# Fused mLSTM, window attention and gated-MLP block with projections and norm

A Trainium2 kernel in Tile, and a series of changes to it. Each change is traced through the code, then its result is given.

The main loop walks 26 input-projection groups and 8 output-projection groups in 16 steps of two 128-row blocks each, issuing three F32R matmuls per block and quarter from high and low splits of weights and activations. Each group ends with four evacuations from PSUM, and the gates, heads, attention and gated MLP run as Python generators that `tick` resumes between matmuls according to modelled engine clocks. `tc.manual_schedule()` keeps each engine in traced order, and Tile supplies the semaphores for the reads and writes as they were traced. Counters in `free` and flags in `st` make sure that a slot's release or a block's write is traced before the code that needs it. The branch results in `yb` are split into `xh` and `xl` for the output projection, after which `yb` is reloaded with the residual.

## The inputs

The reference program's inputs, by name, type and shape:

~~~text
x_prompt: float32 [1, 256, 4096]
x_sample: float32 [8, 1, 4096]
cache_win_k: float32 [1, 8, 128, 4, 128]
cache_win_v: float32 [1, 8, 128, 4, 128]
state_mlstm_C: float32 [1, 8, 6, 128, 256]
state_mlstm_n: float32 [1, 8, 6, 128]
state_mlstm_m: float32 [1, 8, 6]
norm_gain: float32 [1, 4096]
w_in: float32 [1, 4096, 13324]
b_if: float32 [1, 2, 6]
attn_sinks: float32 [1, 12]
m_head_gain: float32 [1, 1536]
c_ln_gain: float32 [1, 1024]
c_ln_bias: float32 [1, 1024]
c_w_s: float32 [1, 8, 128, 128]
c_b_s: float32 [1, 8, 128]
w_out: float32 [1, 4096, 4096]
final_gain: float32 [4096]
~~~

## The kernel

This version passes the check below. Parts that the changes do not touch are left out, as marked.

~~~python
import math
from collections import deque
import numpy as np
import concourse.bass as bass
import concourse.tile as tile
from concourse import mybir
F32 = mybir.dt.float32
F32R = mybir.dt.float32r
AF = mybir.ActivationFunctionType
ALU = mybir.AluOpType
AX = mybir.AxisListType
PSUM = bass.MemoryType.PSUM
DRAM = bass.MemoryType.DRAM
P = 128
D = 4096
KT = D // P
TP = 256
TS = 8
T = TP + TS
AH, AKV = 12, 4
MH, DK, DV = 6, 128, 256
CG = 8
EPS = 1e-6
ISQ = 128.0 ** -0.5
NEG = -1.0e30
SLOPES = [2.0 ** (-8.0 * (h + 1) / AH) for h in range(AH)]
O_AQ, O_AK, O_AV, O_AZ = 0, 1536, 2048, 2560
O_MQ, O_MK, O_MV, O_MI, O_MF, O_MO, O_MZ = 4096, 4864, 5632, 7168, 7174, 7180, 8716
O_CU, O_CV, O_CZ = 10252, 11276, 12300
S_M, S_A, S_C = 0, 12, 24
def _groups():
    gr = []
    for o, tag in ((O_MO, "mo"), (O_MZ, "mz")):
        for i in range(3):
            gr.append([(tag, 4 * i + j, o + P * (4 * i + j)) for j in range(4)])
    for h in range(MH):
        gr.append([("mq", h, O_MQ + P * h), ("mk", h, O_MK + P * h),
                   ("mv", (h, 0), O_MV + 2 * P * h), ("mv", (h, 1), O_MV + 2 * P * h + P)])
    for i in range(3):
        gr.append([("az", 4 * i + j, O_AZ + P * (4 * i + j)) for j in range(4)])
    for i in range(2):
        gr.append([("ak", 2 * i, O_AK + P * 2 * i), ("av", 2 * i, O_AV + P * 2 * i),
                   ("ak", 2 * i + 1, O_AK + P * (2 * i + 1)), ("av", 2 * i + 1, O_AV + P * (2 * i + 1))])
    for i in range(3):
        gr.append([("aq", 4 * i + j, O_AQ + P * (4 * i + j)) for j in range(4)])
    for o, tag in ((O_CZ, "cz"), (O_CU, "cu"), (O_CV, "cv")):
        for i in range(2):
            gr.append([(tag, 4 * i + j, o + P * (4 * i + j)) for j in range(4)])
    return gr
GROUPS = _groups()
TABLES = {AF.Exp: "exp", AF.Sqrt: "sqrt", AF.Sigmoid: "sig", AF.Gelu: "gelu", AF.Ln: "ln"}
NG = len(GROUPS)
NGO = 8
G_GATE = 2
KK = 2
NMX = 3
LAG = 2.5
NCH = KT // KK
SM = {}
def _small_cols():
    off = 0
    for name, n in (("ng", 32), ("fg", 32), ("mhg", 12), ("cg", 8), ("cb", 8), ("slope", 1),
                    ("sinkc", 1), ("sinkr", 12), ("bi", 1), ("bf", 1), ("m0", 8),
                    ("id", 128), ("base", 384), ("bases", 128)):
        SM[name] = (off, n)
        off += n
    return off
NSM = _small_cols()
def body(tc, xt, wi, wg, wo, sm, kc, vc, c0, wst, w00, bs, cgain, cbias,
# ... lines 70 to 72 left out
    with ExitStack() as ctx:
        cp = ctx.enter_context(tc.tile_pool(name="const", bufs=1))
        wp = ctx.enter_context(tc.tile_pool(name="wp", bufs=3))
        bp = ctx.enter_context(tc.tile_pool(name="bp", bufs=2))
        hp = ctx.enter_context(tc.tile_pool(name="hp", bufs=1))
        dp = ctx.enter_context(tc.tile_pool(name="dp", bufs=1, space=DRAM))
        pm = ctx.enter_context(tc.tile_pool(name="pm", bufs=8 - 1 - NMX, space=PSUM))
        px = ctx.enter_context(tc.tile_pool(name="px", bufs=NMX, space=PSUM))
        pn = ctx.enter_context(tc.tile_pool(name="pn", bufs=1, space=PSUM))
        ctx.enter_context(tc.manual_schedule())
        class Phase:
            def __init__(self):
                self.n, self.cm = 0, None
            def switch(self):
                self.close()
                self.cm = tc.tile_pool(name=f"ph{self.n}", bufs=1)
                self.pool = self.cm.__enter__()
                self.n += 1
            def close(self):
                if self.cm is not None:
                    self.cm.__exit__(None, None, None)
                    self.cm = None
            def tile(self, *a, **k):
                return self.pool.tile(*a, **k)
        ph = Phase()
        ph.switch()
        xh = cp.tile([P, KT, T], F32R, name="xh")
        xl = cp.tile([P, KT, T], F32R, name="xl")
        yb = cp.tile([P, KT, T], F32, name="yb")
        sms = cp.tile([P, NSM], F32, name="sms")
        ones = cp.tile([P, P], F32, name="ones")
        epsc = cp.tile([P, 1], F32, name="epsc")
        epsc2 = cp.tile([P, 1], F32, name="epsc2")
        rstd = cp.tile([P, T], F32, name="rstd")
        acc = cp.tile([P, KK, T], F32, name="acc")
        def sc(name, i=0, n=None, rows=slice(None)):
            o, w = SM[name]
            return sms[rows, o + i:o + i + (1 if n is None else n)]
        ident = sms[:, SM["id"][0]:SM["id"][0] + P]
        base = sms[:, SM["base"][0]:SM["base"][0] + 384]
        bases = sms[:, SM["bases"][0]:SM["bases"][0] + P]
        def tr(out, in_):
            n = in_.shape[0]
            PE.transpose(out, in_, ident[:n, :n])
        def tt(eng, out, a, b, op):
            eng.tensor_tensor(out, a, b, op)
        clk = {"V": 0.0, "A": 0.0, "G": 0.0, "P": 0.0}
        cur = [None]
        table = [None]
        def size(ap):
            n = 1
            for d in ap.shape[1:]:
                n *= d
            return n
        class Eng:
            def __init__(self, eng, key, fixed, per):
                self.e, self.k, self.f, self.p = eng, key, fixed, per
            def __getattr__(self, name):
                fn = getattr(self.e, name)
                def call(*a, **k):
# ... lines 133 to 151 left out
                    if name == "activation":
                        ts = TABLES.get(a[2])
                        if ts and ts != table[0]:
                            table[0] = ts
                            cost += 1.28
                    r = cur[0]
                    t = max(clk[self.k], clk["P"], r[1] if r and self.k != "P" else 0.0) + cost
                    if self.k == "P":
                        t = clk["P"] + cost
                    clk[self.k] = t
                    if r:
                        r[1] = max(r[1], t + 0.13)
                    return fn(*a, **k)
                return call
        V = Eng(nc.vector, "V", 0.1, 0.00104)
        A = Eng(nc.scalar, "A", 0.25, 0.00083)
        G = Eng(nc.gpsimd, "G", 0.15, 0.00228)
        PE = Eng(nc.tensor, "P", 0.0, 0.0)
        DQ = nc.sync
        steps = [(g, c) for g in range(NG + NGO) for c in range(NCH)]
        wf_t, wh_t, wl_t = {}, {}, {}
        def load_w(n):
            if n >= len(steps):
                return
            g, c = steps[n]
            src = wi[g] if g < NG else wo[g - NG]
            t = wp.tile([P, KK, 512], F32, name="wf", bufs=3)
            for sl in ((slice(0, 1), slice(1, 2)) if n == 0 else (slice(0, KK),)):
                DQ.dma_start(t[:, sl], src[:, KK * c:KK * c + KK, :][:, sl])
            wf_t[n] = t
        def split_w(n):
            if n >= len(steps):
                return
            t = wf_t.pop(n)
            hi = wp.tile([P, KK, 512], F32R, name="wh")
            lo = wp.tile([P, KK, 512], F32R, name="wl")
            cur[0] = [None, clk["P"]]
            for sl in ((slice(0, 1), slice(1, 2)) if n == 0 else (slice(0, KK),)):
                A.activation(hi[:, sl], t[:, sl], AF.Copy)
                tt(V, lo[:, sl], t[:, sl], hi[:, sl].bitcast(F32), ALU.subtract)
            cur[0] = None
            wh_t[n], wl_t[n] = hi, lo
        def load_x(s):
            if s < NCH:
                nc.sync.dma_start(yb[:, KK * s:KK * s + KK, :], xt[:, KK * s:KK * s + KK, :])
        def split_x(s):
            if s >= NCH:
                return
            for k in range(KK * s, KK * s + KK):
                A.activation(xh[:, k], yb[:, k], AF.Copy, scale=sc("ng", k))
                V.scalar_tensor_tensor(xl[:, k], yb[:, k], sc("ng", k), xh[:, k].bitcast(F32),
                                       ALU.mult, ALU.subtract)
            sl = yb[:, KK * s:KK * s + KK, :]
            if s == 0:
                tt(G, acc, sl, sl, ALU.mult)
            else:
                q = ph.tile([P, KK, T], F32, name="sq2", tag="vt")
                tt(G, q, sl, sl, ALU.mult)
                tt(G, acc, acc, q, ALU.add)
        def rsqrt(out, x, scale, v, t):
            n = out.shape[0]
            A.activation(t, x, AF.Sqrt, scale=scale, bias=epsc[:n, 0:1])
            V.tensor_scalar(v, x, scale, EPS, ALU.mult, ALU.add)
            V.reciprocal(out, t)
            tt(V, t, out, out, ALU.mult)
            tt(V, t, t, v, ALU.mult)
            V.tensor_scalar(t, t, -0.5, 1.5, ALU.mult, ALU.add)
            tt(V, out, out, t, ALU.mult)
        def norm_factor(ps, parts):
            for i, a in enumerate(parts):
                PE.matmul(ps[:, :T], ones, a, start=(i == 0), stop=(i == len(parts) - 1))
            v = hp.tile([P, T], F32, name="es", bufs=2)
            t = hp.tile([P, T], F32, name="es", bufs=2)
            rsqrt(rstd, ps[:, :T], 1.0 / D, v, t)
        def split_y(i):
            A.activation(xh[:, i], yb[:, i], AF.Copy)
            tt(V, xl[:, i], yb[:, i], xh[:, i].bitcast(F32), ALU.subtract)
        gens = deque()
        MAXG = 2
        free = {"mx": NMX, "et": 4, "es": 2, "bias": 2, "pt": 1}
        def wait(tag, n=1):
            while free[tag] < n:
                yield
            free[tag] -= n
        def give(tag):
            free[tag] += 1
        def acq(n=1):
            yield from wait("mx", n)
            ts = [px.tile([P, 512], F32, name="mx") for _ in range(n)]
            return ts if n > 1 else ts[0]
        def rel(n=1):
            free["mx"] += n
        urgent = deque()
        def resume(q, r):
            r[1] = clk["P"]
            cur[0] = r
            try:
                d = next(r[0])
                r[1] += 0.3 + (d or 0.0)
            except StopIteration:
                q.remove(r)
            cur[0] = None
        def tick(force=False):
            for r in list(urgent):
                if force or r[1] <= clk["P"]:
                    resume(urgent, r)
            for r in list(gens)[:MAXG]:
                if force or (r[1] <= clk["P"] and max(clk["V"], clk["A"]) < clk["P"] + LAG):
                    resume(gens, r)
        def spawn(g, q=None):
            (gens if q is None else q).append([g, max(clk["P"], clk["V"], clk["A"]) + 0.3])
        def chain(*gs):
            for g in gs:
                yield from g
        st = {}
        def gate_prep():
            wgf = bp.tile([P, KT, 12], F32, name="wgf", tag="big")
            DQ.dma_start(wgf, wg)
            wgs = bp.tile([P, KT, 102], F32R, name="wgs", tag="big")
            G.memset(wgs.bitcast(F32), 0.0)
            yield 3.0
            for (o, i) in ((0, 0), (32, 6)):
                A.activation(wgs[:, :, o:o + 6], wgf[:, :, i:i + 6], AF.Copy)
                tt(V, wgs[:, :, 64 + o:70 + o], wgf[:, :, i:i + 6],
                   wgs[:, :, o:o + 6].bitcast(F32), ALU.subtract)
            st["wgs"] = wgs
        def gate_mm(c):
            if c == 0:
                st["gps"] = pn.tile([P, 512], F32, name="gps", tag="sn")
            ps, w = st["gps"], st["wgs"]
            for k in range(KK * c, KK * c + KK):
                PE.matmul(ps[:102, :T], w[:, k, :], xh[:, k], start=(k == 0), stop=False)
                PE.matmul(ps[:102, :T], w[:, k, :], xl[:, k], start=False, stop=(k == KT - 1))
        def gates():
            ps = st["gps"]
            R = bp.tile([MH, 14, T], F32, name="R", tag="big")
# ... lines 288 to 310 left out
            tt(V, gg[:, :TP], gi[:, :TP], aa[:, :TP], ALU.subtract)
            V.tensor_tensor_scan(cm[:, :TP], gg[:, :TP], gg[:, :TP], 0.0, ALU.max, ALU.max)
            yield
            tt(V, mt[:, :TP], aa[:, :TP], cm[:, :TP], ALU.add)
            tt(V, t0[:, TP:], gf[:, TP:], sc("m0", 0, 8, rows=slice(0, 6)), ALU.add)
            tt(V, mt[:, TP:], t0[:, TP:], gi[:, TP:], ALU.max)
            tt(V, t1[:, TP:], t0[:, TP:], mt[:, TP:], ALU.subtract)
            tt(V, t2[:, TP:], gi[:, TP:], mt[:, TP:], ALU.subtract)
            row = hp.tile([MH, TP + 2 * TS], F32, name="grow")
# ... lines 320 to 324 left out
            gd = dp.tile([MH, TP + 2 * TS], F32, name="gd")
            ed = dp.tile([MH, TS], F32, name="ed")
# ... lines 327 to 330 left out
            encol = cp.tile([P, 1], F32, name="encol")
# ... lines 332 to 341 left out
            gcol = cp.tile([P, 24], F32, name="gcol")
# ... lines 343 to 345 left out
        def head_loads(h):
            cb = bp.tile([P, 2 * TS, DV + 1], F32, name="cb", tag="big")
            while h >= 2 and ("done", h - 2) not in st:
                tick(True)
            def loads():
                for i in (0, 4):
                    DQ.dma_start(cb[:, i:i + 4], c0[h][:, i:i + 4])
                    yield 3.0
# ... lines 354 to 356 left out
            if h == 0:
                qp = ph.tile([P, MH, 2, 4, 32], F32, name="qp")
                G.memset(qp, 0.0)
                st["qp"] = qp
        def head(h):
# ... lines 362 to 365 left out
            bc = ph.tile([P, TP + 2 * TS], F32, name="bc", bufs=2)
# ... lines 367 to 376 left out
            tmp = ph.tile([P, 2, P], F32, name="tmp")
# ... lines 378 to 380 left out
            va = ph.tile([P, 2, DV + 1], F32, name="va")
# ... lines 382 to 387 left out
            E = ph.tile([P, 384], F32, name="E")
# ... lines 389 to 397 left out
            wsk = hp.tile([P, TS], F32, name="wsk", bufs=2)
            tt(V, wsk, k[:, TP:], bc[:, TP + TS:], ALU.mult)
            yield
            kws = ph.tile([P, 2, P], F32, name="kws")
# ... lines 402 to 405 left out
            vs = ph.tile([TS, DV], F32, name="vs")
# ... lines 407 to 415 left out
            r = hp.tile([P, 12], F32, name="r")
            junk = ph.tile([P, DV], F32, name="junk")
# ... lines 418 to 427 left out
            hn = ph.tile([P, 2, DV], F32, name="hn")
# ... lines 429 to 439 left out
            co = ph.tile([P, DV + 1], F32, name="co")
# ... lines 441 to 446 left out
        def head_s(h, cb, bc, wsk, vs):
            qp = st["qp"]
            vsd = dp.tile([1, TS, DV], F32, name="vsd", bufs=2)
# ... lines 450 to 463 left out
            if h == 0:
                st["sn"] = pn.tile([P, 512], F32, name="sn", tag="sn")
# ... lines 466 to 474 left out
        def head_sample_end():
            sn, encol = st["sn"], st["encol"]
            r = hp.tile([P, 12], F32, name="r")
            junk = ph.tile([P, DV], F32, name="junk")
# ... lines 479 to 485 left out
            hn = ph.tile([P, 2, DV], F32, name="hn")
# ... lines 487 to 500 left out
        def attn_kv(g):
            kT, vT, vtok = st["kT"], st["vT"], st["vtok"]
            ps = yield from acq()
            for b in range(2):
                tr(ps[:, P * b:P * b + P], vT[:, g, P * b:P * b + P])
            yield
            A.activation(vtok[:, g], ps[:, :256].rearrange("p (b d) -> p b d", b=2), AF.Copy)
            rel()
            DQ.dma_start(o_kv[0, :, g], kT[:, g, P:])
            DQ.dma_start(o_kv[1, :, g], vT[:, g, P:])
        def attn_head(h):
            q = st[("aq", h)]
            g = h // 3
            kT, vtok = st["kT"], st["vtok"]
            yield from wait("bias")
            bias = ph.tile([P, 384], F32, name="bias", bufs=2)
            A.activation(bias, base, AF.Copy, scale=SLOPES[h])
# ... lines 518 to 521 left out
            r = hp.tile([P, 8], F32, name="ar", bufs=2)
            for b, (lo, hi) in enumerate(((0, P), (P, 384))):
                V.tensor_tensor_reduce(out=bias[:, lo:hi], in0=bias[:, lo:hi], in1=sp[:, lo:hi], scale=1.0,
                                       scalar=sc("sinkr", h), op0=ALU.add, op1=ALU.max,
                                       accum_out=r[:, b:b + 1])
            rel()
            V.tensor_scalar(r[:, 0:2], r[:, 0:2], -1.0, None, ALU.mult)
            V.tensor_scalar(r[:, 2:4], r[:, 0:2], sc("sinkr", h), None, ALU.add)
            for b, (lo, hi) in enumerate(((0, P), (P, 384))):
                A.activation(bias[:, lo:hi], bias[:, lo:hi], AF.Exp, bias=r[:, b:b + 1],
                             accum_out=r[:, 4 + b:5 + b])
            A.activation(r[:, 2:4], r[:, 2:4], AF.Exp)
# ... lines 534 to 536 left out
            for b, (lo, hi) in enumerate(((0, P), (P, 384))):
                V.tensor_scalar(bias[:, lo:hi], bias[:, lo:hi], r[:, 6 + b:7 + b], None, ALU.mult)
            yield
            tp = yield from acq()
            for b in range(3):
                tr(tp[:, P * b:P * b + P], bias[:, P * b:P * b + P])
            give("bias")
            yield from wait("pt")
            pt = ph.tile([P, 384], F32, name="pt")
            A.activation(pt, tp[:, :384], AF.Copy)
            rel()
            yield
            op = yield from acq()
            PE.matmul(op[:, 0:TP], vtok[:, g, 0], pt[:, 0:256], start=True, stop=False)
            PE.matmul(op[:, P:TP], vtok[:, g, 1], pt[:, 256:384], start=False, stop=True)
            give("pt")
            yield
            ys = yb[:, S_A + h, :TP]
            tt(V, ys, ys, op[:, :TP], ALU.mult)
            rel()
        def attn_sample_loads():
            Kc = bp.tile([P, TS, AKV, P], F32, name="Kc", tag="big")
            Vc = bp.tile([P, TS, AKV, P], F32, name="Vc", tag="big")
            def loads():
                for dst, src in ((Kc, kc), (Vc, vc)):
                    for i in range(0, TS, 2):
                        DQ.dma_start(dst[:, i:i + 2], src[:, i:i + 2])
                        yield 4.0
            spawn(loads(), urgent)
            pad = ph.tile([P, TS, AKV, 32], F32, name="pad")
            prod = ph.tile([P, AKV, 32], F32, name="prod")
            G.memset(pad, 0.0)
            G.memset(prod, 0.0)
            st.update(Kc=Kc, Vc=Vc, pad=pad, prod=prod)
        def attn_sample():
            kT, vT, qs, Kc, Vc, pad, prod = [st[n] for n in ("kT", "vT", "qs", "Kc", "Vc", "pad", "prod")]
            for b in range(TS):
                V.tensor_copy(pad[:, b, :, 3 * b:3 * b + 3],
                              qs[:, :, b].rearrange("p (g j) -> p g j", j=3))
            for g in range(AKV):
                tt(V, prod[:, g, :24].rearrange("p (b j) -> p b j", j=3),
                   qs[:, 3 * g:3 * g + 3, :].rearrange("p j b -> p b j"),
                   kT[:, g, TP:].unsqueeze(2).broadcast_to([P, TS, 3]), ALU.mult)
            yield
            sp, sq = yield from acq(2)
            for b in range(TS):
                for g in range(AKV):
                    PE.matmul(sp[32 * g:32 * g + 32, :P], pad[:, b, g], Kc[:, b, g],
                              start=(b == 0), stop=(b == TS - 1), tile_position=(0, 32 * g))
            PE.matmul(sq[:, 0:1], prod.rearrange("p g q -> p (g q)"), ones[:, 0:1], start=True, stop=True)
            yield
            L = ph.tile([P, P + 1], F32, name="Ls")
            r = hp.tile([P, 12], F32, name="r")
            V.scalar_tensor_tensor(L[:, :P], bases, sc("slope"), sp[:, :P], ALU.mult, ALU.add)
            V.tensor_copy(L[:, P:], sq[:, 0:1])
            rel(2)
            V.tensor_reduce(r[:, 0:1], L, axis=AX.X, op=ALU.max)
            V.tensor_scalar(r[:, 0:1], r[:, 0:1], sc("sinkc"), -1.0, ALU.max, ALU.mult)
            A.activation(L, L, AF.Exp, bias=r[:, 0:1], accum_out=r[:, 1:2])
            A.activation(r[:, 2:3], sc("sinkc"), AF.Exp, bias=r[:, 0:1])
            G.memset(pad, 0.0)
            yield
            tt(V, r[:, 3:4], r[:, 1:2], r[:, 2:3], ALU.add)
            V.reciprocal(r[:, 3:4], r[:, 3:4])
            V.tensor_scalar(L, L, r[:, 3:4], None, ALU.mult)
            dg = ph.tile([P, P], F32, name="dg", tag="prod")
            V.tensor_scalar(dg, ident, L[:, P:P + 1], None, ALU.mult)
            yield
            tp = yield from acq()
            tr(tp[:, :P], L[:, :P])
            PE.matmul(tp[:, P:2 * P], ones, dg, start=True, stop=True)
            yield
            pnb = ph.tile([P, P], F32, name="pnb", tag="Ls")
            for b in range(TS):
                V.tensor_copy(pad[:, b, :, 3 * b:3 * b + 3],
                              tp[:, :P].rearrange("p (g q) -> p g q", g=AKV)[:, :, 3 * b:3 * b + 3])
            for g in range(AKV):
                tt(V, pnb[:, 24 * g:24 * g + 24].rearrange("p (b j) -> p b j", j=3),
                   tp[:, P + 32 * g:P + 32 * g + 24].rearrange("p (b j) -> p b j", j=3),
                   vT[:, g, TP:].unsqueeze(2).broadcast_to([P, TS, 3]), ALU.mult)
            rel()
            yield
# ... lines 619 to 623 left out
            yield
            V.tensor_copy(dg, op[:, :P])
            rel()
            yield
            ot = yield from acq()
            tr(ot[:, :P], dg)
            yield
            for g in range(AKV):
                tt(V, pnb[:, 24 * g:24 * g + 24], pnb[:, 24 * g:24 * g + 24],
                   ot[:, 32 * g:32 * g + 24], ALU.add)
                ys = yb[:, S_A + 3 * g:S_A + 3 * g + 3, TP:]
                tt(V, ys, ys, pnb[:, 24 * g:24 * g + 24].rearrange("p (b j) -> p j b", j=3), ALU.mult)
            rel()
        def gmlp_prep():
            wm = ph.tile([P, CG, P], F32, name="wm")
            Z = ph.tile([P, CG, P], F32, name="Z")
            w0 = ph.tile([TS, CG], F32, name="w0")
            wI = ph.tile([TS, CG, TS], F32, name="wI")
# ... lines 642 to 650 left out
            for i in range(2):
                ps = yield from acq()
                PE.matmul(ps, ones, wm[:, 4 * i:4 * i + 4].rearrange("p g t -> p (g t)"), start=True, stop=True)
                yield
                for g in range(4):
# ... lines 656 to 661 left out
        def gmlp_tr(i):
            while ("gl", 4 * i + 3) not in st:
                yield
            gl = [st.pop(("gl", 4 * i + j)) for j in range(4)]
            yield
            if i == 0:
                st["TM"] = bp.tile([P, 3, 1024], F32, name="TM", tag="big")
                st["bst"] = ph.tile([P, 3, 2, 6], F32, name="bst")
# ... lines 670 to 678 left out
        def gmlp_ln():
            TM, bst, wm, Z, wI = [st[n] for n in ("TM", "bst", "wm", "Z", "wI")]
            mv = ph.tile([P, 3, 8], F32, name="mvs")
# ... lines 682 to 687 left out
            for g in range(CG):
                ps = yield from acq()
                sl = slice(P * g, P * g + P)
                PE.matmul(ps[:, 0:P], TM[:, 0, sl], wm[:, g], start=True, stop=True)
                PE.matmul(ps[:, P:TP], TM[:, 1, sl], wm[:, g], start=True, stop=True)
                PE.matmul(ps[:, TP:T], TM[:TS, 2, sl], wI[:, g], start=True, stop=True)
                s = ph.tile([P, T], F32, name="sg_s")
                V.scalar_tensor_tensor(s[:, :TP].rearrange("p (b t) -> p b t", b=2),
                                       ps[:, :TP].rearrange("p (b t) -> p b t", b=2), sc("cg", g),
                                       Z[:, g].unsqueeze(1).broadcast_to([P, 2, P]), ALU.mult, ALU.add)
                V.scalar_tensor_tensor(s[:, TP:], ps[:, TP:T], sc("cg", g),
                                       Z[:, g, 0:1].broadcast_to([P, TS]), ALU.mult, ALU.add)
                tt(V, yb[:, S_C + g], yb[:, S_C + g], s, ALU.mult)
                rel()
                split_y(S_C + g)
                st["c", g] = True
                yield
                if g > 0:
                    DQ.dma_start(yb[:, S_C + g - 1, :], xt[:, S_C + g - 1, :])
            DQ.dma_start(yb[:, S_C + g, :], xt[:, S_C + g, :])
            gb = bp.tile([P, 2, 1024], F32, name="gb", tag="big")
            DQ.dma_start(gb[:, 0], cgain.broadcast_to([P, 1024]))
            DQ.dma_start(gb[:, 1], cbias.broadcast_to([P, 1024]))
            yield 6.0
            for b, n, dst in ((1, P, o_cvp), (2, TS, o_cvs)):
                tt(G, TM[:n, b], TM[:n, b], gb[:n, 0], ALU.mult)
                tt(G, TM[:n, b], TM[:n, b], gb[:n, 1], ALU.add)
                yield
                DQ.dma_start(dst, TM[:n, b])
        def gated(kind, i, t):
            yield 1.5
            s = t
            if kind not in ("mo", "cv"):
                yield from wait("es")
                s = hp.tile([P, T], F32, name="es", bufs=2)
            if kind == "mo":
                A.activation(yb[:, S_M + i], t, AF.Sigmoid)
            elif kind == "mz":
                y = yb[:, S_M + i]
                A.activation(s, t, AF.Sigmoid)
                tt(V, y, y, t, ALU.mult)
                yield
                V.scalar_tensor_tensor(y, s, sc("mhg", i), y, ALU.mult, ALU.mult)
                give("es")
            elif kind in ("az", "cz"):
                A.activation(s, t, AF.Sigmoid)
                yield
                tt(V, yb[:, (S_A if kind == "az" else S_C) + i], t, s, ALU.mult)
                give("es")
            elif kind == "cu":
                y = yb[:, S_C + i]
                A.activation(s, t, AF.Gelu)
                yield
                tt(V, y, y, s, ALU.mult)
                give("es")
            else:
                gl = ph.tile([P, T], F32, name=f"gl{i % 4}", bufs=1)
                A.activation(gl, t, AF.Gelu)
                st["gl", i] = gl
            give("et")
        def first_norm():
            yield
            ps = yield from acq()
            yield from wait("es", 2)
            norm_factor(ps, [acc[:, 0], acc[:, 1]])
            rel()
            give("es")
            give("es")
            for i in range(4):
                y = yb[:, S_M + i]
                tt(V, y, y, rstd, ALU.mult)
                A.activation(y, y, AF.Sigmoid)
                yield
        def evac(g, kind, i, ps):
            if g == 0:
                A.activation(yb[:, S_M + i], ps, AF.Copy)
            elif kind in ("mo", "mz", "az", "cz", "cu", "cv"):
                while not free["et"]:
                    tick(True)
                free["et"] -= 1
                t = hp.tile([P, T], F32, name="et", bufs=4)
                tt(V, t, ps, rstd, ALU.mult)
                spawn(gated(kind, i, t), urgent)
            elif kind == "mq":
                q = ph.tile([P, T], F32, name="q")
                tt(V, q, ps, rstd, ALU.mult)
                st["mq", i] = q
            elif kind == "mk":
                k = ph.tile([P, T], F32, name="k")
                V.scalar_tensor_tensor(k, ps, ISQ, rstd, ALU.mult, ALU.mult)
                st["mk", i] = k
            elif kind == "mv":
                h, f = i
                if f == 0:
                    st["mv", h] = ph.tile([P, 2, T], F32, name="vt")
                tt(V, st["mv", h][:, f], ps, rstd, ALU.mult)
            elif kind in ("ak", "av"):
                if "kT" not in st:
                    st["kT"] = ph.tile([P, AKV, T], F32, name="kT")
                    st["vT"] = ph.tile([P, AKV, T], F32, name="vT")
                    st["vtok"] = ph.tile([P, AKV, 2, P], F32, name="vtok")
                    st["qs"] = ph.tile([P, AH, TS], F32, name="qs")
                tt(V, st["kT" if kind == "ak" else "vT"][:, i], ps, rstd, ALU.mult)
            elif kind == "aq":
                q = ph.tile([P, T], F32, name=f"aq{i % 4}")
# ... lines 793 to 795 left out
        def after_group(g):
            kinds = [x[0] for x in GROUPS[g]]
            if g == G_GATE:
                spawn(gates())
            if kinds[0] == "mq":
# ... lines 801 to 805 left out
            elif kinds[0] == "aq":
                for x in GROUPS[g]:
                    spawn(attn_head(x[1]))
                if GROUPS[g][-1][1] == AH - 1:
                    spawn(attn_sample())
            elif kinds[0] == "cv":
                i = GROUPS[g][0][1] // 4
                tg = gmlp_tr(i)
                spawn(chain(tg, gmlp_ln()) if i == 1 else tg)
        def before_group(g):
            if g == G_GATE - 1:
                spawn(gate_prep())
            if g < NG:
                x = GROUPS[g][0]
                if x[:2] in (("ak", 0), ("cv", 0)):
                    drain()
                    ph.switch()
                if x[:2] == ("cv", 0):
                    spawn(gmlp_prep())
                if x[0] == "mq":
                    head_loads(x[1])
                if x == ("aq", 0, O_AQ):
                    attn_sample_loads()
        def evac_out(i, ps):
            y = yb[:, i]
            tt(V, y, ps, y, ALU.add)
            if i >= KT - 4:
                s = hp.tile([P, T], F32, name="et", bufs=4) if i < KT - 1 else acc[:, 1]
                A.activation(s, y, AF.Square)
                last.append(s)
            elif i == 0:
                A.activation(acc[:, 0], y, AF.Square)
            else:
                s = hp.tile([P, T], F32, name="es", bufs=2)
                A.activation(s, y, AF.Square)
                tt(G, acc[:, 0], acc[:, 0], s, ALU.add)
            A.activation(y, y, AF.Copy, scale=sc("fg", i))
            if i == 0:
                A.activation(epsc2, epsc, AF.Sqrt)
        last = []
        def drain():
            while gens or urgent:
                tick(True)
        G.memset(epsc, EPS)
        G.memset(ones, 1.0)
# ... lines 851 to 866 left out
        for n, (g, c) in enumerate(steps):
            if c == 0:
                before_group(g)
                main_ps = [pm.tile([P, 512], F32, name="mp") for _ in range(4)]
# ... lines 871 to 874 left out
                split_x(c + 2)
            split_w(n + 2)
            if g == NG:
                for i in (KK * c, KK * c + 1):
                    if i < S_C:
                        nc.sync.dma_start(yb[:, i, :], xt[:, i, :])
            if g == NG - 1 and c >= 1 and KK * (c - 1) < S_C:
                for i in range(KK * (c - 1), KK * c):
                    split_y(i)
            if g == NG and KK * c + KK > S_C:
                while ("c", KK * c + KK - 1 - S_C) not in st:
                    tick(True)
            wh, wl = wh_t.pop(n), wl_t.pop(n)
            for j in range(4):
                tick()
                out = main_ps[j][:, :T]
                for kk in range(KK):
                    k = KK * c + kk
                    s = slice(P * j, P * j + P)
                    PE.matmul(out, wh[:, kk, s], xh[:, k], start=(k == 0), stop=False)
                    PE.matmul(out, wh[:, kk, s], xl[:, k], start=False, stop=False)
                    PE.matmul(out, wl[:, kk, s], xh[:, k], start=False, stop=(k == KT - 1))
                if c == NCH - 1:
                    if g < NG:
                        kind, i, _ = GROUPS[g][j]
                        evac(g, kind, i, out)
                    else:
                        evac_out(4 * (g - NG) + j, out)
            if g == G_GATE:
                gate_mm(c)
            if c == NCH - 1 and g < NG:
                if g == 0:
                    spawn(first_norm(), urgent)
# ... lines 908 to 910 left out
        norm_factor(px.tile([P, 512], F32, name="mx"), [acc[:, 0]] + last)
        q = [nc.sync, nc.scalar]
        i = 0
        for m in (2, 2, 4, 4, 4, 4, 4, 4, 4):
            for k in range(i, i + m):
                tt(G if k % 4 == 3 else V, yb[:, k], yb[:, k], rstd, ALU.mult)
            q[0].dma_start(o_y[:, i:i + m, :], yb[:, i:i + m, :])
            q.reverse()
            i += m
_OUTS = {
    "o_y": (P, KT, T), "o_kv": (2, P, AKV, P + TS), "o_cp": (MH, P, DV + 1), "o_mp": (MH, 1),
    "o_cs": (MH, P, TS, DV + 1), "o_ms": (MH, TS), "o_cvp": (P, 1024), "o_cvs": (TS, 1024),
}
def _layout(inp):
    a = {k: np.asarray(v) for k, v in inp.items()}
    C = np.ascontiguousarray
# ... lines 927 to 929 left out
    out = {}
    out["xt"] = C(x.T.reshape(KT, P, T).transpose(1, 0, 2))
    out["wi"] = C(w.reshape(KT, P, -1)[:, :, idx].reshape(KT, P, NG, 512).transpose(2, 1, 0, 3))
    out["wg"] = C(w[:, O_MI:O_MI + 12].reshape(KT, P, 12).transpose(1, 0, 2))
    rows = np.concatenate([np.arange(1536, 3072), np.arange(0, 1536), np.arange(3072, 4096)])
    wo = a["w_out"][0][rows]
    out["wo"] = C(wo.reshape(KT, P, NGO, 512).transpose(2, 1, 0, 3))
    out["kc"] = C(a["cache_win_k"][0].transpose(3, 0, 2, 1))
    out["vc"] = C(a["cache_win_v"][0].transpose(1, 0, 2, 3))
# ... lines 939 to 947 left out
    def put(name, v, r=P):
        o, n = SM[name]
        sm[:r, o:o + n] = v
    put("ng", a["norm_gain"][0].reshape(KT, P).T)
    put("fg", a["final_gain"].reshape(KT, P).T)
    put("mhg", a["m_head_gain"][0].reshape(12, P).T)
    put("cg", a["c_ln_gain"][0].reshape(CG, P).T)
# ... lines 955 to 976 left out
_INS = ["xt", "wi", "wg", "wo", "sm", "kc", "vc", "c0", "wst", "w00", "bs", "cgain", "cbias"]
def kernel(**inputs):
# ... lines 979 to 983 left out
    for name in _INS:
        args[name] = nc.dram_tensor(name, arrays[name].shape, F32, kind="ExternalInput").ap()
    for name, shape in _OUTS.items():
        args[name] = nc.dram_tensor(name, shape, F32, kind="ExternalOutput").ap()
# ... lines 988 to 1002 left out
~~~

## The check

Each version is built for the chip and then run in the instruction-level simulator with its race detector on. The run must end, and the outputs must be finite and agree with the reference within bounds. A version can fail by a data race (a PSUM bank conflict among them), a semaphore race, a deadlock, NaN or inf, wrong values, a read of memory that it has not written, or a refusal by the build. The simulator fills memory that was never written with NaN and refuses most reads of bytes that still belong to an earlier tile. Tile gives a tile its slot at its first write; tiles of one tag take their slots in the order in which the code first writes them, while other ready work may be reordered; a deadlock over slots is found when the kernel is built.

## Change 1, to the kernel above

~~~diff
--- before.py
+++ after.py
@@ -228,7 +228,7 @@
             tt(V, xl[:, i], yb[:, i], xh[:, i].bitcast(F32), ALU.subtract)
         gens = deque()
         MAXG = 2
-        free = {"mx": NMX, "et": 4, "es": 2, "bias": 2, "pt": 1}
+        free = {"mx": NMX, "et": 3, "es": 2, "bias": 2, "pt": 1}
         def wait(tag, n=1):
             while free[tag] < n:
                 yield
@@ -259,7 +259,7 @@
                 if force or (r[1] <= clk["P"] and max(clk["V"], clk["A"]) < clk["P"] + LAG):
                     resume(gens, r)
         def spawn(g, q=None):
-            (gens if q is None else q).append([g, max(clk["P"], clk["V"], clk["A"]) + 0.3])
+            (gens if q is None else q).append([g, clk["P"]])
         def chain(*gs):
             for g in gs:
                 yield from g
@@ -599,14 +599,14 @@
             tt(V, r[:, 3:4], r[:, 1:2], r[:, 2:3], ALU.add)
             V.reciprocal(r[:, 3:4], r[:, 3:4])
             V.tensor_scalar(L, L, r[:, 3:4], None, ALU.mult)
-            dg = ph.tile([P, P], F32, name="dg", tag="prod")
+            dg = ph.tile([P, P], F32, name="dg")
             V.tensor_scalar(dg, ident, L[:, P:P + 1], None, ALU.mult)
             yield
             tp = yield from acq()
             tr(tp[:, :P], L[:, :P])
             PE.matmul(tp[:, P:2 * P], ones, dg, start=True, stop=True)
             yield
-            pnb = ph.tile([P, P], F32, name="pnb", tag="Ls")
+            pnb = ph.tile([P, P], F32, name="pnb")
             for b in range(TS):
                 V.tensor_copy(pad[:, b, :, 3 * b:3 * b + 3],
                               tp[:, :P].rearrange("p (g q) -> p g q", g=AKV)[:, :, 3 * b:3 * b + 3])
@@ -700,7 +700,6 @@
                 tt(V, yb[:, S_C + g], yb[:, S_C + g], s, ALU.mult)
                 rel()
                 split_y(S_C + g)
-                st["c", g] = True
                 yield
                 if g > 0:
                     DQ.dma_start(yb[:, S_C + g - 1, :], xt[:, S_C + g - 1, :])
@@ -715,7 +714,7 @@
                 yield
                 DQ.dma_start(dst, TM[:n, b])
         def gated(kind, i, t):
-            yield 1.5
+            yield
             s = t
             if kind not in ("mo", "cv"):
                 yield from wait("es")
@@ -765,7 +764,7 @@
                 while not free["et"]:
                     tick(True)
                 free["et"] -= 1
-                t = hp.tile([P, T], F32, name="et", bufs=4)
+                t = hp.tile([P, T], F32, name="et", bufs=3)
                 tt(V, t, ps, rstd, ALU.mult)
                 spawn(gated(kind, i, t), urgent)
             elif kind == "mq":
@@ -830,7 +829,7 @@
             y = yb[:, i]
             tt(V, y, ps, y, ALU.add)
             if i >= KT - 4:
-                s = hp.tile([P, T], F32, name="et", bufs=4) if i < KT - 1 else acc[:, 1]
+                s = hp.tile([P, T], F32, name="et", bufs=3) if i < KT - 1 else acc[:, 1]
                 A.activation(s, y, AF.Square)
                 last.append(s)
             elif i == 0:
@@ -881,9 +880,6 @@
             if g == NG - 1 and c >= 1 and KK * (c - 1) < S_C:
                 for i in range(KK * (c - 1), KK * c):
                     split_y(i)
-            if g == NG and KK * c + KK > S_C:
-                while ("c", KK * c + KK - 1 - S_C) not in st:
-                    tick(True)
             wh, wl = wh_t.pop(n), wl_t.pop(n)
             for j in range(4):
                 tick()
~~~

The change drops `st["c", g]` and the loop awaiting it before output matmuls, cuts "et" to three in counter and slots, gives `dg` and `pnb` their own tags, and makes spawned and gated work eligible sooner. Two things are to be checked: whether every `split_y(S_C + g)` is still traced before group `NG` reads that block of `xh` and `xl`, and whether three "et" slots cover every tile live at once.

`split_y(S_C + g)` in `gmlp_ln` writes blocks 24 to 31 of `xh` and `xl`; group `NG` reads them two per step at c = 12 to 15. Only unforced `tick()` calls now advance `gmlp_ln`. A step has 24 matmuls of 264 columns, 2.7 µs at the warm rate in the Trainium skill, page "TensorE: Matmul & The Clock Gate". Its `split_w` books A for 1.10, a 0.13 hand-over and V for 1.16, so V is taken for 2.4 µs. A block then chains five V and A calls: 1.69 + 5 × 0.13 + 0.3 = 2.64. It is due again 5.0 µs after its step began, so a block takes about two steps. Seven gaps make about 14 steps, and the Gelu pieces and the normalization of `TM` come first.

For "et", counter and slots are both 3, `give("et")` follows the last reader, and `evac_out` takes three for i = 28 to 30. That place holds.

The later blocks are split after their matmuls are traced. Those read what `split_x` left, so group `NG` computes `o_y` from stale input.

Verdict: it gives wrong values.

Result: the version gave wrong values.

~~~text
output 0 (1, 256, 4096): relative error 1.466e-01 (under 2e-2 is asked for); farthest at (0, 1, 474): -0.8703099489212036 for 1.278236985206604
output 1 (8, 1, 4096): relative error 1.445e-01 (under 2e-2 is asked for); farthest at (1, 0, 419): -2.9607393741607666 for -1.1223982572555542
output 2 (1, 1, 128, 4, 128): relative error 4.658e-07 (under 2e-2 is asked for); farthest at (0, 0, 62, 2, 2): -1.8230514526367188 for -1.82304847240448
output 3 (1, 1, 128, 4, 128): relative error 4.655e-07 (under 2e-2 is asked for); farthest at (0, 0, 88, 0, 106): -1.3966383934020996 for -1.3966355323791504
output 4 (1, 8, 1, 4, 128): relative error 4.560e-07 (under 2e-2 is asked for); farthest at (0, 2, 0, 0, 106): -2.1075754165649414 for -2.107577323913574
[cut]
~~~

## Change 2, to the kernel above

~~~diff
--- before.py
+++ after.py
@@ -228,7 +228,7 @@
             tt(V, xl[:, i], yb[:, i], xh[:, i].bitcast(F32), ALU.subtract)
         gens = deque()
         MAXG = 2
-        free = {"mx": NMX, "et": 4, "es": 2, "bias": 2, "pt": 1}
+        free = {"mx": NMX, "et": 3, "es": 2, "bias": 2, "pt": 1}
         def wait(tag, n=1):
             while free[tag] < n:
                 yield
@@ -259,7 +259,7 @@
                 if force or (r[1] <= clk["P"] and max(clk["V"], clk["A"]) < clk["P"] + LAG):
                     resume(gens, r)
         def spawn(g, q=None):
-            (gens if q is None else q).append([g, max(clk["P"], clk["V"], clk["A"]) + 0.3])
+            (gens if q is None else q).append([g, clk["P"]])
         def chain(*gs):
             for g in gs:
                 yield from g
~~~

The change lowers the "et" counter from 4 to 3 while its tiles keep `bufs=4`, and makes spawned generators eligible at `clk["P"]`. Two things are to be checked: whether `tick(True)` in `evac` always reaches a `give("et")` with three credits, and whether each generator started sooner still traces its reads of tiles and `st` entries after their writes.

`evac` takes a credit before it writes `t`, so with three credits at most three of the four "et" slots are in use. When none is free, `tick(True)` resumes everything in `urgent` whatever its time. A `gated` piece stops at most at its first yield, at `wait("es")` and at one yield holding "es". At most two pieces hold "es"; the next forced pass makes them trace their last op and give both credits, and the third follows. `first_norm` takes and returns both "es" credits inside one resume. The loop always reaches a `give("et")`.

`spawn` only appends; a body runs at a later `next` inside `tick`. `gated` is spawned after `tt(V, t, ps, rstd, ALU.mult)`, and `gmlp_tr` polls `("gl", 4 * i + 3)`. `attn_sample` reads entries stored by `evac` in group 15 and at the start of group 17 and is spawned after group 19; the eight DMAs into `Kc` and `Vc`, 4.3 µs apart, fit in the three groups between. `gate_prep` starts one group before `gate_mm` needs `wgs`, so an earlier start widens that gap. "mx", "bias" and "pt" credits equal their slots. Every read still follows its write.

Verdict: it passes the check.

Result: the version passed the check.

## Change 3, to the kernel above

~~~diff
--- before.py
+++ after.py
@@ -259,7 +259,7 @@
                 if force or (r[1] <= clk["P"] and max(clk["V"], clk["A"]) < clk["P"] + LAG):
                     resume(gens, r)
         def spawn(g, q=None):
-            (gens if q is None else q).append([g, max(clk["P"], clk["V"], clk["A"]) + 0.3])
+            (gens if q is None else q).append([g, clk["P"]])
         def chain(*gs):
             for g in gs:
                 yield from g
@@ -599,14 +599,14 @@
             tt(V, r[:, 3:4], r[:, 1:2], r[:, 2:3], ALU.add)
             V.reciprocal(r[:, 3:4], r[:, 3:4])
             V.tensor_scalar(L, L, r[:, 3:4], None, ALU.mult)
-            dg = ph.tile([P, P], F32, name="dg", tag="prod")
+            dg = ph.tile([P, P], F32, name="dg")
             V.tensor_scalar(dg, ident, L[:, P:P + 1], None, ALU.mult)
             yield
             tp = yield from acq()
             tr(tp[:, :P], L[:, :P])
             PE.matmul(tp[:, P:2 * P], ones, dg, start=True, stop=True)
             yield
-            pnb = ph.tile([P, P], F32, name="pnb", tag="Ls")
+            pnb = ph.tile([P, P], F32, name="pnb")
             for b in range(TS):
                 V.tensor_copy(pad[:, b, :, 3 * b:3 * b + 3],
                               tp[:, :P].rearrange("p (g q) -> p g q", g=AKV)[:, :, 3 * b:3 * b + 3])
@@ -700,7 +700,6 @@
                 tt(V, yb[:, S_C + g], yb[:, S_C + g], s, ALU.mult)
                 rel()
                 split_y(S_C + g)
-                st["c", g] = True
                 yield
                 if g > 0:
                     DQ.dma_start(yb[:, S_C + g - 1, :], xt[:, S_C + g - 1, :])
@@ -715,7 +714,7 @@
                 yield
                 DQ.dma_start(dst, TM[:n, b])
         def gated(kind, i, t):
-            yield 1.5
+            yield
             s = t
             if kind not in ("mo", "cv"):
                 yield from wait("es")
@@ -765,7 +764,7 @@
                 while not free["et"]:
                     tick(True)
                 free["et"] -= 1
-                t = hp.tile([P, T], F32, name="et", bufs=4)
+                t = hp.tile([P, T], F32, name="et", bufs=3)
                 tt(V, t, ps, rstd, ALU.mult)
                 spawn(gated(kind, i, t), urgent)
             elif kind == "mq":
@@ -830,7 +829,7 @@
             y = yb[:, i]
             tt(V, y, ps, y, ALU.add)
             if i >= KT - 4:
-                s = hp.tile([P, T], F32, name="et", bufs=4) if i < KT - 1 else acc[:, 1]
+                s = hp.tile([P, T], F32, name="et", bufs=3) if i < KT - 1 else acc[:, 1]
                 A.activation(s, y, AF.Square)
                 last.append(s)
             elif i == 0:
@@ -881,9 +880,6 @@
             if g == NG - 1 and c >= 1 and KK * (c - 1) < S_C:
                 for i in range(KK * (c - 1), KK * c):
                     split_y(i)
-            if g == NG and KK * c + KK > S_C:
-                while ("c", KK * c + KK - 1 - S_C) not in st:
-                    tick(True)
             wh, wl = wh_t.pop(n), wl_t.pop(n)
             for j in range(4):
                 tick()
~~~

The change sets the "et" tiles to `bufs=3` with the counter still 4, removes the `st["c", g]` flag and its wait loop, separates the `dg` and `pnb` tags, and shortens spawn and `gated` delays. Two things are to be checked: whether no "et" tile is first written before the release of the slot it needs is traced, and whether `split_y(S_C + g)` precedes group `NG`'s reads of `xh` and `xl`.

In a group of kind "az", the last step calls `tick()` before each j and `evac` after it. Four credits let all four `evac` calls pass without a forced tick, so pieces 0 to 2 fill the three "et" slots. Piece 0 is resumed at j = 1 (first yield) and at j = 2 (takes "es", Sigmoid on A). That call leaves it due at least 0.47 + 0.13 + 0.3 = 0.90 µs later. Six matmuls of 264 columns advance the clock 0.67 µs, by the Trainium skill's page "TensorE: Matmul & The Clock Gate", so j = 3 does not resume it.

`evac` for j = 3 then traces `tt(V, t, ps, rstd, ALU.mult)` into a fourth "et" tile. It waits for piece 0's slot, whose last reader is the `tt` on V that multiplies `t` by `s`, traced later. V keeps traced order under `tc.manual_schedule()`, and the same page calls VectorE a strict FIFO, so that reader stands behind the waiting write: three slots, none released, and the fourth PSUM bank stays held.

The dropped `st["c", g]` wait removes the order before group `NG` too, but the slot circle is met first, at build.

Verdict: it deadlocks.

Result: the version deadlocked.

~~~text
DeadlockException: Deadlock detected!
Tile wf_7505 (needed by I-7506, InstDMACopy from kernel.py::180) is waiting for a slot of tag 'wf' (without tag= or offset=, a tile's tag is its name) of pool 'wp' (bufs=3); all of that tag's slots are held by wf_7367, wf_7413, wf_7469.
Tile et_7463 (needed by I-7464, InstTensorTensor from kernel.py::164) is waiting for a slot of tag 'et' (without tag= or offset=, a tile's tag is its name) of pool 'hp' (bufs=3); all of that tag's slots are held by et_7425, et_7443, et_7453.
Tile es_7488 (needed by I-7489, InstActivation from kernel.py::164) is waiting for a slot of tag 'es' (without tag= or offset=, a tile's tag is its name) of pool 'hp' (bufs=2); all of that tag's slots are held by es_7445, es_7455.
[cut]
~~~

## Change 4, to the kernel above

This one passes the check and is taken as given; a later change starts from it.

~~~diff
--- before.py
+++ after.py
@@ -242,12 +242,13 @@
         def rel(n=1):
             free["mx"] += n
         urgent = deque()
+        NOW = object()
         def resume(q, r):
             r[1] = clk["P"]
             cur[0] = r
             try:
                 d = next(r[0])
-                r[1] += 0.3 + (d or 0.0)
+                r[1] = clk["P"] if d is NOW else r[1] + 0.3 + (d or 0.0)
             except StopIteration:
                 q.remove(r)
             cur[0] = None
~~~

## Change 5, on top of change 4

~~~diff
--- before.py
+++ after.py
@@ -702,7 +702,7 @@
                 rel()
                 split_y(S_C + g)
                 st["c", g] = True
-                yield
+                yield NOW
                 if g > 0:
                     DQ.dma_start(yb[:, S_C + g - 1, :], xt[:, S_C + g - 1, :])
             DQ.dma_start(yb[:, S_C + g, :], xt[:, S_C + g, :])
@@ -716,7 +716,7 @@
                 yield
                 DQ.dma_start(dst, TM[:n, b])
         def gated(kind, i, t):
-            yield 1.5
+            yield 1.5 if kind != "cv" else None
             s = t
             if kind not in ("mo", "cv"):
                 yield from wait("es")
~~~

The change makes `gmlp_ln` yield `NOW` after each `split_y`, and drops the extra 1.5 delay in `gated` for kind "cv". Two things are to be checked: whether `gmlp_tr(0)` has traced its reads of each `gl` tile before a later "cv" tile takes that slot, and whether each reload of `yb[:, S_C + g - 1, :]` stays ordered after the last reads of the old block.

A "cv" piece writes `gl{i % 4}`, one slot each, on its second resume. `gmlp_tr(0)` is spawned after group 24 and polls `("gl", 3)`. `drain()` ran before that group, so at most `gmlp_prep` stands ahead of it in `gens` and `MAXG = 2` admits both. Piece 4 is evacuated at c = 15 of group 25, 61 ticks later. Both halves lose the same 1.5, so the one-group gap between `gl` i and i + 4 remains. Half of `TM` is 3 × 512 columns, a few microseconds of work inside some 40. The slots are read before they are taken again.

The reload of block g - 1 is traced in pass g, after the `tt` and `split_y` that read its old contents, and Tile makes the DMA wait for those reads. `NOW` brings that reload and pass g + 1 forward: `rel()` and the last read of `s` are traced before the yield. `st["c", g]` is set before it too, and the main loop still waits on that flag. The residual reads of blocks 24 to 31 come in groups `NG` + 6 and `NG` + 7, far behind the last reload.

Verdict: it passes the check.

Result: the version passed the check.

## Change 6, to the kernel above

~~~diff
--- before.py
+++ after.py
@@ -715,7 +715,7 @@
                 yield
                 DQ.dma_start(dst, TM[:n, b])
         def gated(kind, i, t):
-            yield 1.5
+            yield
             s = t
             if kind not in ("mo", "cv"):
                 yield from wait("es")
~~~

The change removes the 1.5 delay from the first yield of `gated`, so each gated activation becomes eligible sooner after its evacuation. Two things are to be checked: whether `gmlp_tr(0)` has traced its reads of the `gl` tiles before later "cv" pieces take those slots, and whether the "es" counter still keeps `gated` and `first_norm` within two live tiles.

`gated` writes `gl{i % 4}` after its first yield and sets `st["gl", i]`. `gmlp_tr(0)` is spawned after group 24; `drain()` before that group emptied `gens`, so at most `gmlp_prep` is ahead of it, and `MAXG = 2` resumes both. Sixty ticks of steps 0 to 14 and one of step 15 pass before piece 4 is evacuated. Pieces 0 to 3 become ready 1.5 sooner, as do pieces 4 to 7, so the distance of one group is unchanged. The half of `TM` to fill is 3 × 512 columns, about 1.6 µs per pass on V against some 40 µs. The reads come first.

"es" has `bufs=2` and two credits. A piece takes one before creating `s` and returns it after the V op that reads `s`, so a third tile is first written only behind a traced release. `first_norm` takes both and gives both within one resume, during group 1, when only "mo" pieces, which use no "es", are spawned. The uncounted tiles in `evac_out` come after the `drain()` that finished the last "cu" piece. Two live tiles remain the limit.

Verdict: it passes the check.

Result: the version passed the check.

## Change 7, on top of change 2

~~~diff
--- before.py
+++ after.py
@@ -599,14 +599,14 @@
             tt(V, r[:, 3:4], r[:, 1:2], r[:, 2:3], ALU.add)
             V.reciprocal(r[:, 3:4], r[:, 3:4])
             V.tensor_scalar(L, L, r[:, 3:4], None, ALU.mult)
-            dg = ph.tile([P, P], F32, name="dg", tag="prod")
+            dg = ph.tile([P, P], F32, name="dg")
             V.tensor_scalar(dg, ident, L[:, P:P + 1], None, ALU.mult)
             yield
             tp = yield from acq()
             tr(tp[:, :P], L[:, :P])
             PE.matmul(tp[:, P:2 * P], ones, dg, start=True, stop=True)
             yield
-            pnb = ph.tile([P, P], F32, name="pnb", tag="Ls")
+            pnb = ph.tile([P, P], F32, name="pnb")
             for b in range(TS):
                 V.tensor_copy(pad[:, b, :, 3 * b:3 * b + 3],
                               tp[:, :P].rearrange("p (g q) -> p g q", g=AKV)[:, :, 3 * b:3 * b + 3])
@@ -765,7 +765,7 @@
                 while not free["et"]:
                     tick(True)
                 free["et"] -= 1
-                t = hp.tile([P, T], F32, name="et", bufs=4)
+                t = hp.tile([P, T], F32, name="et", bufs=3)
                 tt(V, t, ps, rstd, ALU.mult)
                 spawn(gated(kind, i, t), urgent)
             elif kind == "mq":
@@ -830,7 +830,7 @@
             y = yb[:, i]
             tt(V, y, ps, y, ALU.add)
             if i >= KT - 4:
-                s = hp.tile([P, T], F32, name="et", bufs=4) if i < KT - 1 else acc[:, 1]
+                s = hp.tile([P, T], F32, name="et", bufs=3) if i < KT - 1 else acc[:, 1]
                 A.activation(s, y, AF.Square)
                 last.append(s)
             elif i == 0:
@@ -881,9 +881,6 @@
             if g == NG - 1 and c >= 1 and KK * (c - 1) < S_C:
                 for i in range(KK * (c - 1), KK * c):
                     split_y(i)
-            if g == NG and KK * c + KK > S_C:
-                while ("c", KK * c + KK - 1 - S_C) not in st:
-                    tick(True)
             wh, wl = wh_t.pop(n), wl_t.pop(n)
             for j in range(4):
                 tick()
~~~

The change removes the main loop's wait on `st["c", g]`, reduces the "et" tiles to `bufs=3`, and gives `dg` and `pnb` their own tags. Two things are to be checked: whether each `split_y(S_C + g)` is traced before group `NG` issues matmuls on that block of `xh` and `xl`, and whether the phase pool still fits in SBUF with `dg` and `pnb` in slots of their own.

Blocks 24 to 31 of `xh` and `xl` are written by `split_y(S_C + g)`, one per pass of `gmlp_ln`, and read at c = 12 to 15 of group `NG`, two per step. The flag is still set but no line tests it, so unforced ticks set the pace. Each step, `split_w` puts 1.10 on A, then 0.13, then 1.16 on V: V is booked 2.4 µs from the step's start. A pass appends 1.69 of chained V and A work, five hand-overs of 0.13 and 0.3, so it is due again at 5.0 µs. The Trainium skill's page "TensorE: Matmul & The Clock Gate" gives 2.7 µs for 24 matmuls of 264 columns, so a pass takes about two steps.

The last of eight splits therefore lies about 14 steps behind the first, which itself follows the delayed Gelu pieces and the `TM` normalization. Block 31 is read at c = 15. Later blocks are read with `split_x` data still in place.

In SBUF, `dg` and `pnb` add 2 × 512 bytes per partition and the dropped "et" slot frees 264 × 4 = 1056. The pool fits, and `o_y` comes out wrong.

Verdict: it gives wrong values.

Result: the version gave wrong values.

~~~text
output 0 (1, 256, 4096): relative error 1.634e-01 (under 2e-2 is asked for); farthest at (0, 1, 474): -1.1287753582000732 for 1.278236985206604
output 1 (8, 1, 4096): relative error 1.618e-01 (under 2e-2 is asked for); farthest at (2, 0, 307): -2.697754383087158 for -0.9857692718505859
output 2 (1, 1, 128, 4, 128): relative error 4.658e-07 (under 2e-2 is asked for); farthest at (0, 0, 62, 2, 2): -1.8230514526367188 for -1.82304847240448
output 3 (1, 1, 128, 4, 128): relative error 4.655e-07 (under 2e-2 is asked for); farthest at (0, 0, 88, 0, 106): -1.3966383934020996 for -1.3966355323791504
output 4 (1, 8, 1, 4, 128): relative error 4.560e-07 (under 2e-2 is asked for); farthest at (0, 2, 0, 0, 106): -2.1075754165649414 for -2.107577323913574
[cut]
~~~
